# A change to a kernel

A Trainium2 kernel in Tile. Each change is traced through the code before it is run; then its result is given, and at the end why.

## The inputs

From the reference program:

~~~python
D_MODEL = 1024
BATCH = 1
SEQ = 2048
DEPTH = 1
CHUNK = 64
POOL_WIDTH = 1024
POOL_WINDOWS = (2, 4, 8, 16)
POOL_GROUPS = len(POOL_WINDOWS)
POOL_GROUP_WIDTH = POOL_WIDTH // POOL_GROUPS
HGRN_WIDTH = 1024
HGRN_EXPAND = 128
HGRN_HEADS = HGRN_WIDTH // HGRN_EXPAND
HGRN_HEAD_V = HGRN_WIDTH // HGRN_HEADS
MIX_WIDTH = POOL_WIDTH + HGRN_WIDTH
IN_WIDTH = 2 * POOL_WIDTH + 4 * HGRN_WIDTH
EPS = 1e-6
kernel_name = "hybrid_pool_hgrn2_adaln_block"
_drawn_inputs = setup_inputs
def setup_inputs(seed: int = 0) -> dict:
    key = jax.random.key(seed)
    ks = jax.random.split(key, 12)
    f32 = jnp.float32
    x = jax.random.normal(ks[0], (BATCH, SEQ, D_MODEL), f32)
    c = jax.random.normal(ks[1], (BATCH, D_MODEL), f32)
    norm_pre_w = 1.0 + 0.05 * jax.random.normal(ks[2], (DEPTH, D_MODEL), f32)
    ada_w = 0.5 * D_MODEL ** -0.5 * jax.random.normal(ks[3], (DEPTH, D_MODEL, 3 * D_MODEL), f32)
    ada_b = 0.01 * jax.random.normal(ks[4], (DEPTH, 3 * D_MODEL), f32)
    w_in = D_MODEL ** -0.5 * jax.random.normal(ks[5], (DEPTH, D_MODEL, IN_WIDTH), f32)
    pool_w = POOL_GROUP_WIDTH ** -0.5 * jax.random.normal(
        ks[6], (DEPTH, POOL_GROUPS, POOL_GROUP_WIDTH, POOL_GROUP_WIDTH), f32)
    pool_scale = 1.0 + 0.05 * jax.random.normal(ks[7], (DEPTH, POOL_WIDTH), f32)
    hgrn_lower_bounds = 0.5 * jax.random.normal(ks[8], (DEPTH, HGRN_WIDTH), f32)
    hgrn_norm_w = 1.0 + 0.05 * jax.random.normal(ks[9], (DEPTH, HGRN_HEAD_V), f32)
    w_out = MIX_WIDTH ** -0.5 * jax.random.normal(ks[10], (DEPTH, MIX_WIDTH, D_MODEL), f32)
    norm_post_w = 1.0 + 0.05 * jax.random.normal(ks[11], (DEPTH, D_MODEL), f32)
    return {"x": x, "c": c, "norm_pre_w": norm_pre_w, "ada_w": ada_w, "ada_b": ada_b,
            "w_in": w_in, "pool_w": pool_w, "pool_scale": pool_scale,
            "hgrn_lower_bounds": hgrn_lower_bounds, "hgrn_norm_w": hgrn_norm_w,
            "w_out": w_out, "norm_post_w": norm_post_w}
def setup_inputs(seed=0):
    import zlib
    import numpy as np
    out = dict(_drawn_inputs(seed))
    spreads = {}
    factors = {'ada_b': 4.513, 'pool_scale': 5.579, 'hgrn_norm_w': 4.362, 'norm_post_w': 3.601}
    for name, (base, spread) in spreads.items():
        noise = np.random.default_rng([zlib.crc32(name.encode()), seed]).standard_normal(out[name].shape)
        drawn = base * np.exp(spread * noise) if base else spread * noise
        out[name] = __import__('jax').numpy.asarray(drawn.astype(out[name].dtype))
    for name, factor in factors.items():
        out[name] = (out[name] * factor).astype(out[name].dtype)
    return out
~~~

## The kernel

This version passes the check below.

~~~python
from contextlib import nullcontext
import numpy as np
import concourse.bacc as bacc
import concourse.bass as bass
from concourse import mybir
from concourse.bass_utils import run_bass_kernel_spmd
from concourse.masks import make_identity
from concourse.tile import TileContext
F32 = mybir.dt.float32
F32R = mybir.dt.float32r
BF16 = mybir.dt.bfloat16
U8 = mybir.dt.uint8
AF = mybir.ActivationFunctionType
ALU = mybir.AluOpType
PSUM = bass.MemoryType.PSUM
DRAM = bass.MemoryType.DRAM
P = 128
D = 1024
KB = D // P
KH = KB // 2
T = 2048
DEPTH = 1
HALF = 1024
BLK = 512
C = 128
NC_ = BLK // C
HEADS = 8
WINDOWS = (2, 4, 8, 16)
GW = 256
EPS = 1e-6
U0, G0, Q0, F0, V0, H0 = 0, 1024, 2048, 3072, 4096, 5120
MB = 16
L_ = 16
def view(ap, offset, dims):
    return bass.AP(tensor=ap.tensor, offset=ap.offset + offset, ap=[ap.ap[0]] + [list(d) for d in dims])
def build(nc, tc, a):
    w_in = a["w_in"][0].rearrange("(k p) n -> p k n", p=P)
    w_out = a["w_out"][0].rearrange("(k p) n -> p k n", p=P)
    ada_w = a["ada_w"][0].rearrange("(p j) n -> p j n", j=KB)
    x = a["x"][0]
    out = a["out"][0]
    with tc.tile_pool(name="dram", bufs=1, space=DRAM) as dram, \
            tc.tile_pool(name="const", bufs=1) as cp, \
            tc.tile_pool(name="big", bufs=1) as big, \
            tc.tile_pool(name="psum", bufs=1, space=PSUM) as pp:
        wup = dram.tile([D, D], F32, name="wup")
        mix = dram.tile([T // P, P, MB, P], F32, name="mix")
        hsd = dram.tile([8, P, KH, BLK], F32, name="hsd")
        gnrow = dram.tile([1, D], F32, name="gnrow")
        def s_tile(name, shape=(P, 2, BLK), dt=F32R):
            return big.tile(list(shape), dt, name=name, tag="s", bufs=28)
        def w_tile(name):
            return big.tile([P, 2, BLK], F32R, name=name, tag="w", bufs=6)
        def raw_tile(name, shape, dt=F32):
            return big.tile(shape, dt, name=name, tag="raw", bufs=2)
        def bank(tag, shape=(P, BLK)):
            bufs = {"mm": 3, "lv": 2, "o": 1, "kv": 1, "tp": 1}[tag]
            return pp.tile(list(shape), F32, name="ps_" + tag, tag="ps_" + tag, bufs=bufs)
        ident = cp.tile([P, P], F32, name="ident")
        make_identity(nc, ident)
        ones_r = cp.tile([P, P], F32R, name="ones_r")
        ones = ones_r.bitcast(F32)
        nc.vector.memset(ones, 1.0)
        mhalf = cp.tile([P, 4], F32, name="mhalf")
        nc.vector.memset(mhalf, -0.5)
        rc = cp.tile([P, 4, 16], F32, name="rc")
        for g, w in enumerate(WINDOWS):
            for t in range(w - 1):
                nc.gpsimd.memset(rc[:, g, t:t + 1], float(np.float32(w) / np.float32(t + 1)))
        accs = []
        for i in range(2):
            t_ = cp.tile([P, NC_, C], F32, name=f"attn{i}")
            d_ = cp.tile([P, NC_, 32], F32, name=f"diag{i}")
            nc.gpsimd.memset(t_, 0.0)
            nc.gpsimd.memset(d_, 0.0)
            accs.append((t_, d_))
        state = [cp.tile([P, P], F32, name=f"state{h}") for h in range(HEADS)]
        halo = cp.tile([P, KB, L_], F32, name="halo")
        nc.gpsimd.memset(halo, 0.0)
        vec = cp.tile([P, 64], F32, name="vec")
        af = cp.tile([P, KB], F32, name="af")
        lb = cp.tile([P, KB], F32, name="lb")
        omlb = cp.tile([P, KB], F32, name="omlb")
        def rstd_of(ss, n, inv):
            nc.gpsimd.tensor_scalar(ss, ss, inv, EPS, ALU.mult, ALU.add)
            nc.gpsimd.tensor_tensor(ss, ss, mhalf[:, 0:n], ALU.pow)
        loads = []
        def load(dst, src):
            with tc.issue_after(loads[-1]) if loads else nullcontext():
                loads.append(nc.sync.dma_start(dst, src).ins)
        def modulate(eng, dst, src, k):
            if eng is nc.scalar:
                nc.scalar.activation(dst, src, AF.Identity, scale=af[:, k:k + 1], bias=sh[:, k:k + 1])
            else:
                eng.tensor_scalar(dst, src, af[:, k:k + 1], sh[:, k:k + 1], ALU.mult, ALU.add)
        def part(hi, lo, raw):
            nc.scalar.copy(hi, raw)
            nc.vector.tensor_tensor(lo, raw, hi.bitcast(F32), ALU.subtract)
        wsp_cm = tc.tile_pool(name="wsp", bufs=1)
        wsp = wsp_cm.__enter__()
        ws_cm = tc.tile_pool(name="ws", bufs=1)
        ws = ws_cm.__enter__()
        def short(name, tag, bufs=1, n=BLK, pool=None):
            return (pool or wsp).tile([P, n], F32, name=name, tag=tag, bufs=bufs)
        masks = {0: cp.tile([P, P], U8, name="mask0"), 1: cp.tile([P, 64], U8, name="mask1")}
        nc.vector.tensor_copy(masks[0], ident)
        nc.vector.tensor_copy(masks[1], ident.rearrange("p (n two) -> p n two", two=2)[:, :, 0])
        mt = wsp.tile([P, 64], F32, name="mt", tag="hx", bufs=1)
        for m in (2, 4, 8, 16):
            n = 64 // m
            mv = mt.rearrange("p (n m) -> p n m", m=m)
            nc.gpsimd.memset(mt, 1.0)
            nc.gpsimd.affine_select(out=mv, in_=mv, compare_op=ALU.is_ge, fill=0.0, base=0,
                                    pattern=[[-2 * m, n], [0, m]], channel_multiplier=1)
            nc.gpsimd.affine_select(out=mv, in_=mv, compare_op=ALU.is_ge, fill=0.0, base=m - 1,
                                    pattern=[[2 * m, n], [0, m]], channel_multiplier=-1)
            masks[m] = cp.tile([P, 16], U8, name=f"mask{m}")
            for q in range(4):
                qs = slice(q * 32, (q + 1) * 32)
                nc.vector.tensor_copy(masks[m][qs], mt[qs, q * 16:(q + 1) * 16])
        wup_v = wup.rearrange("(k p) n -> p k n", p=P)
        names = ("A11", "S1", "S2", "A12", "S3", "S4", "A22")
        S = {}
        stage = {(b, h): [s_tile("xn", dt=F32) for _ in range(2)] for b in range(2) for h in range(2)}
        stage[1, 1][1] = ws.tile([P, 2, BLK], F32, name="xn", tag="qk", bufs=3)
        def operand(raws):
            r = []
            for raw in raws:
                hi, lo = s_tile("hi"), s_tile("lo")
                for k in range(2):
                    part(hi[:, k], lo[:, k], raw[:, k])
                    r.append((hi[:, k], lo[:, k]))
            return r
        def fold_pool(g):
            raw = raw_tile("wraw", [P, KB, GW])
            load(raw, w_in[:, :, U0 + g * GW:U0 + (g + 1) * GW])
            pw = ws.tile([P, 2, GW], F32, name="pw", tag="f", bufs=2)
            load(pw, a["pool_w"][0, g].rearrange("(b p) n -> p b n", p=P))
            pwh = ws.tile([P, 2, GW], F32R, name="pwh", tag="v", bufs=2)
            pwl = ws.tile([P, 2, GW], F32R, name="pwl", tag="g", bufs=2)
            nc.gpsimd.tensor_copy(pwh, pw)
            nc.gpsimd.tensor_tensor(pwl, pw, pwh.bitcast(F32), ALU.subtract)
            wuT = {}
            wo = [s_tile("wo", (P, 4, GW), F32) for _ in range(2)]
            for k4 in range(0, KB, 4):
                for b in range(2):
                    ps = bank("lv")
                    for k in range(4):
                        nc.tensor.transpose(ps[:, k * P:(k + 1) * P], raw[:, k4 + k, b * P:(b + 1) * P], ident)
                    w = wuT[b, k4] = w_tile("wuT")
                    part(w[:, 0], w[:, 1], ps)
                for k2 in range(k4, k4 + 4, 2):
                    ps = bank("mm", (P, 2, GW))
                    for k in range(2):
                        ds = slice((k2 - k4 + k) * P, (k2 - k4 + k + 1) * P)
                        for b in range(2):
                            w = wuT[b, k4]
                            nc.tensor.matmul(ps[:, k], w[:, 0, ds], pwh[:, b], start=b == 0, stop=False)
                            nc.tensor.matmul(ps[:, k], w[:, 0, ds], pwl[:, b], start=False, stop=False)
                            nc.tensor.matmul(ps[:, k], w[:, 1, ds], pwh[:, b], start=False, stop=b == 1)
                    nc.scalar.copy(wo[k4 // 4][:, k2 - k4:k2 - k4 + 2], ps)
            def store():
                for k4 in range(2):
                    nc.sync.dma_start(wup_v[:, k4 * 4:k4 * 4 + 4, g * GW:(g + 1) * GW], wo[k4])
            return store
        ct = cp.tile([P, KB], F32, name="ct")
        load(ct, a["c"][0].rearrange("(p j) -> p j", j=KB))
        rows = wsp.tile([P, P], F32, name="rows", tag="w0", bufs=1)
        nc.vector.memset(rows, 0.0)
        nc.scalar.dma_start(rows[0:8], a["norm_pre_w"][0].rearrange("(k p) -> k p", p=P))
        nc.scalar.dma_start(rows[8:32], a["ada_b"][0].rearrange("(k p) -> k p", p=P))
        nc.scalar.dma_start(rows[32:40], a["hgrn_lower_bounds"][0].rearrange("(k p) -> k p", p=P))
        nc.scalar.dma_start(rows[40:48], a["pool_scale"][0].rearrange("(k p) -> k p", p=P))
        nc.scalar.dma_start(rows[48:49], a["hgrn_norm_w"])
        b0 = cp.tile([P, KB], F32, name="b0")
        mx = cp.tile([P, KB], F32, name="mx")
        sm = cp.tile([P, KB], F32, name="sm")
        vps = bank("tp", (P, P))
        nc.tensor.transpose(vps, rows, ident)
        nc.vector.tensor_copy(vec, vps[:, 0:64])
        nc.vector.tensor_copy(b0, vec[:, 32:40])
        nc.vector.tensor_copy(mx, b0)
        nc.vector.tensor_tensor(b0, b0, mx, ALU.subtract)
        nc.scalar.activation(b0, b0, AF.Exp)
        nc.vector.tensor_copy(sm, b0)
        nc.vector.reciprocal(sm, sm)
        nc.vector.tensor_tensor(sm, b0, sm, ALU.mult)
        nc.vector.tensor_tensor(lb, sm, sm, ALU.subtract)
        nc.vector.tensor_scalar(omlb, lb, -1.0, 1.0, ALU.mult, ALU.add)
        sc = cp.tile([P, KB], F32, name="sc")
        nc.scalar.activation(sc, ct, AF.Sigmoid)
        nc.vector.tensor_tensor(sc, sc, ct, ALU.mult)
        acc = [ws.tile([P, D], F32, name="acc", tag="qk", bufs=3) for _ in range(2)]
        def ada_part(half, j0):
            for j in range(j0, j0 + 2):
                t_ = s_tile("ada", (P, D), F32)
                load(t_, ada_w[:, j, half * D:(half + 1) * D])
                with tc.high_priority():
                    if j == 0:
                        nc.vector.tensor_scalar(acc[half], t_, sc[:, 0:1], None, ALU.mult)
                    else:
                        nc.vector.scalar_tensor_tensor(acc[half], t_, sc[:, j:j + 1], acc[half], ALU.mult, ALU.add)
        def first_x(s):
            xt = [s_tile("xt", (P, D), F32) for _ in range(2)]
            for i in range(2):
                load(xt[i], x[s * 256 + i * P:s * 256 + (i + 1) * P])
            with tc.high_priority():
                ss = wsp.tile([P, 2], F32, name="ss", tag="ss", bufs=4)
                for i in range(2):
                    junk = wsp.tile([P, D], BF16, name="junk", tag="wh", bufs=1)
                    nc.scalar.activation(junk, xt[i], AF.Square, accum_out=ss[:, i:i + 1])
                rstd_of(ss, 2, 1.0 / D)
                for i in range(2):
                    nc.vector.tensor_scalar(xt[i], xt[i], ss[:, i:i + 1], None, ALU.mult)
                for k in range(0, KB, 2):
                    ps = bank("kv" if k % 4 else "tp", (P, 2, 2 * P))
                    for kk in range(2):
                        for i in range(2):
                            nc.tensor.transpose(ps[:, kk, i * P:(i + 1) * P], xt[i][:, (k + kk) * P:(k + kk + 1) * P], ident)
                    nc.scalar.copy(stage[s // 2, k // KH][k % KH // 2][:, :, s % 2 * 256:(s % 2 + 1) * 256], ps)
        folded = [fold_pool(0), fold_pool(1)]
        ada_part(1, 0)
        ada_part(1, 2)
        folded.append(fold_pool(2))
        first_x(0)
        ada_part(1, 4)
        ada_part(1, 6)
        first_x(1)
        ada_part(0, 0)
        ada_part(0, 2)
        first_x(2)
        folded.append(fold_pool(3))
        first_x(3)
        ada_part(0, 4)
        ada_part(0, 6)
        mod = bank("o", (P, 2, KB))
        sh = cp.tile([P, KB], F32, name="sh")
        with tc.high_priority():
            for half in (1, 0):
                for k in range(KB):
                    nc.tensor.matmul(mod[:, half, k:k + 1], acc[half][:, k * P:(k + 1) * P], ones[:, 0:1],
                                     start=True, stop=True)
                if half:
                    nc.vector.tensor_tensor(af, mod[:, 1], vec[:, 16:24], ALU.add)
                    nc.vector.scalar_tensor_tensor(af, af, 1.0, vec[:, 0:8], ALU.add, ALU.mult)
                else:
                    nc.vector.tensor_tensor(sh, mod[:, 0], vec[:, 8:16], ALU.add)
        def granule(parts, ld=nc.sync.dma_start):
            raw = raw_tile("wraw", [P, KB, 2 * P])
            for i, (src, c0) in enumerate(parts):
                ld(raw[:, :, i * P:(i + 1) * P], src[:, :, c0:c0 + P])
            B11, B12 = raw[:, 0:KH, 0:P], raw[:, 0:KH, P:]
            B21, B22 = raw[:, KH:, 0:P], raw[:, KH:, P:]
            T1 = big.tile([P, KH, P], F32, name="T1", tag="tt", bufs=1)
            def put(src):
                w = w_tile("w")
                wv = w.rearrange("p s (k n) -> p s k n", n=P)
                part(wv[:, 0], wv[:, 1], src)
                return wv
            r = [put(B11)]
            nc.gpsimd.tensor_tensor(T1, B12, B11, ALU.subtract)
            r.append(put(T1))
            nc.gpsimd.tensor_tensor(B12, B22, B12, ALU.subtract)
            nc.gpsimd.tensor_tensor(B11, B22, T1, ALU.subtract)
            r.append(put(B11))
            r.append(put(B21))
            r.append(put(B12))
            r.append(put(B22))
            nc.gpsimd.tensor_tensor(B21, B21, B11, ALU.subtract)
            r.append(put(B21))
            return r
        def product(ps, w, s, start):
            for k in range(KH):
                for a_, b_ in ((0, 0), (0, 1), (1, 0)):
                    nc.tensor.matmul(ps, w[:, a_, k], s[k][b_], start=start and k == a_ == b_ == 0,
                                     stop=k == KH - 1 and a_ == 1, skip_group_check=not start)
        def quad(W, c12, c21, c22):
            X, Z, Y = bank("mm"), bank("mm"), bank("mm")
            product(X, W[0], S["A11"], True)
            with tc.high_priority():
                nc.scalar.copy(c21, X)
            product(Z, W[1], S["S1"], True)
            with tc.high_priority():
                nc.scalar.copy(c22, Z)
                nc.gpsimd.tensor_tensor(c22, c22, c21, ALU.add)
            product(Y, W[2], S["S2"], True)
            with tc.high_priority():
                nc.vector.tensor_tensor(c12, Y, c21, ALU.add)
            product(X, W[3], S["A12"], False)
            product(Y, W[4], S["S3"], False)
            with tc.high_priority():
                nc.vector.tensor_tensor(c22, Y, c22, ALU.add)
            product(Z, W[5], S["S4"], False)
            with tc.high_priority():
                nc.vector.tensor_tensor(c12, Z, c12, ALU.add)
            product(Y, W[6], S["A22"], False)
            with tc.high_priority():
                nc.vector.tensor_tensor(c21, Y, c21, ALU.add)
            return X
        def first_sums():
            engines = {(0, 0): (nc.vector, nc.scalar), (1, 0): (nc.scalar, nc.vector), (1, 1): (nc.vector, nc.gpsimd),
                       (0, 1): (nc.gpsimd, nc.scalar)}
            for q in ((0, 0), (1, 0), (1, 1), (0, 1)):
                for k in range(KH):
                    t_ = stage[q][k // 2][:, k % 2]
                    modulate(engines[q][k % 2], t_, t_, q[1] * KH + k)
                if q == (0, 0):
                    S["A11"] = operand(stage[q])
            A11, A12, A21, A22 = stage[0, 0], stage[0, 1], stage[1, 0], stage[1, 1]
            S1 = [s_tile("s1", dt=F32) for _ in range(2)]
            for j in range(2):
                for k in range(2):
                    nc.vector.tensor_tensor(S1[j][:, k], A21[j][:, k], A22[j][:, k], ALU.add)
                    nc.gpsimd.tensor_tensor(A21[j][:, k], A11[j][:, k], A21[j][:, k], ALU.subtract)
                    nc.vector.tensor_tensor(A11[j][:, k], S1[j][:, k], A11[j][:, k], ALU.subtract)
            S["S1"] = operand(S1)
            S["S2"] = operand(A11)
            S["A12"] = operand(A12)
            for j in range(2):
                for k in range(2):
                    nc.gpsimd.tensor_tensor(A12[j][:, k], A12[j][:, k], A11[j][:, k], ALU.subtract)
            S["S3"] = operand(A21)
            S["S4"] = operand(A12)
            S["A22"] = operand(A22)
        def second_sums(i):
            n = P // 2
            xt = wsp.tile([P, D], F32, name="x1", tag="x1", bufs=1)
            for b in range(2):
                t = HALF + b * BLK + i * n
                nc.sync.dma_start(xt[b * n:(b + 1) * n], x[t:t + n])
            ss = wsp.tile([P, 1], F32, name="ss1", tag="ss1", bufs=2)
            junk = wsp.tile([P, D], BF16, name="junk", tag="wh", bufs=1)
            nc.scalar.activation(junk, xt, AF.Square, accum_out=ss)
            rstd_of(ss, 1, 1.0 / D)
            nc.vector.tensor_scalar(xt, xt, ss, None, ALU.mult)
            for k in range(0, KH, 2):
                ps = bank("tp", (P, 4, P))
                hc = short("hc", "hx").rearrange("p (k j t) -> p k j t", k=2, t=n)
                hs = short("hs", "og", 3).rearrange("p (k j t) -> p k j t", k=2, t=n)
                for j in range(4):
                    kk = k + j // 2 + j % 2 * KH
                    nc.tensor.transpose(ps[:, j], xt[:, kk * P:(kk + 1) * P], ident)
                    to = hc[:, j // 2, j % 2 * 2:j % 2 * 2 + 2].rearrange("p b t -> p (b t)")
                    modulate(nc.scalar if j % 2 else nc.vector, to, ps[:, j], kk)
                A11, A21, A12, A22 = (hc[:, :, j] for j in range(4))
                S1, S2, S3, S4 = (hs[:, :, j] for j in range(4))
                nc.gpsimd.tensor_tensor(S1, A21, A22, ALU.add)
                nc.gpsimd.tensor_tensor(S2, S1, A11, ALU.subtract)
                nc.gpsimd.tensor_tensor(S3, A11, A21, ALU.subtract)
                nc.gpsimd.tensor_tensor(S4, A12, S2, ALU.subtract)
                for j, t_ in ((0, hc), (4, hs)):
                    for kk in range(2):
                        nc.sync.dma_start(hsd[j:j + 4, :, k + kk, i * n:(i + 1) * n].rearrange("j p t -> p j t"), t_[:, kk])
        def load_sums():
            of = {"A11": 0, "A12": 2, "A22": 3, "S1": 4, "S2": 5, "S3": 6, "S4": 7}
            for n in names:
                raws = [s_tile("sum", dt=F32), raw_tile("sum", [P, 2, BLK]) if n == names[-1] else s_tile("sum", dt=F32)]
                for j, raw in enumerate(raws):
                    nc.sync.dma_start(raw, hsd[of[n], :, 2 * j:2 * j + 2])
                S[n] = operand(raws)
        def gate_row():
            gn = wsp.tile([P, D], F32, name="gn", tag="x1", bufs=1)
            for j in range(KB):
                t_ = ws.tile([P, D], F32, name="adag", tag="qk", bufs=3)
                nc.sync.dma_start(t_, ada_w[:, j, 2 * D:3 * D])
                if j == 0:
                    nc.vector.tensor_scalar(gn, t_, sc[:, 0:1], None, ALU.mult)
                else:
                    nc.vector.scalar_tensor_tensor(gn, t_, sc[:, j:j + 1], gn, ALU.mult, ALU.add)
            r_ = [ws.tile([P, D], F32, name="rowb", tag="qk", bufs=3)[0:1] for _ in range(2)]
            nc.sync.dma_start(r_[0], a["ada_b"][:, 2 * D:3 * D])
            nc.sync.dma_start(r_[1], a["norm_post_w"])
            for n in range(2):
                ns = slice(n * BLK, (n + 1) * BLK)
                ps = bank("lv")
                nc.tensor.matmul(ps, ones, gn[:, ns], start=True, stop=True)
                nc.vector.tensor_tensor(r_[0][:, ns], ps[0:1], r_[0][:, ns], ALU.add)
            nc.vector.tensor_tensor(r_[0], r_[0], r_[1], ALU.mult)
            nc.sync.dma_start(gnrow, r_[0])
        def store_mix(kb, t0, src):
            j = t0 // P
            nc.sync.dma_start(mix[j:j + NC_, :, kb].rearrange("j p t -> p j t"), src.rearrange("p (j t) -> p j t", t=P))
        def pool_block(kb, t0, ue, last_ue, gate, pre):
            g = kb // 2
            win = WINDOWS[g]
            L = win - 1
            nc.gpsimd.tensor_copy(ue[:, 0:L_], last_ue)
            s_ = short("s_", "w0", n=L_ + BLK)
            sg = short("sg", "og", 3)
            nc.scalar.activation(sg, gate, AF.Sigmoid)
            nc.vector.tensor_tensor(sg, gate, sg, ALU.mult)
            nc.vector.tensor_tensor(s_[:, 2:], ue[:, 2:], ue[:, 1:-1], ALU.add)
            d = 2
            while d < win:
                s2 = short("s2", "wh", n=L_ + BLK)
                lo_ = 2 * d
                nc.vector.tensor_tensor(s2[:, lo_:], s_[:, lo_:], s_[:, lo_ - d:-d], ALU.add)
                s_, d = s2, 2 * d
                if d < win:
                    s3 = short("s3", "w0", n=L_ + BLK)
                    lo_ = 2 * d
                    nc.vector.tensor_tensor(s3[:, lo_:], s_[:, lo_:], s_[:, lo_ - d:-d], ALU.add)
                    s_, d = s3, 2 * d
            if t0 == 0:
                nc.vector.tensor_tensor(s_[:, L_:L_ + L], s_[:, L_:L_ + L], rc[:, g, 0:L], ALU.mult)
            dd = s_[:, L_:]
            nc.vector.scalar_tensor_tensor(dd, dd, 1.0 / win, ue[:, L_:], ALU.mult, ALU.subtract)
            nc.vector.tensor_tensor(sg, sg, dd, ALU.mult)
            store_mix(kb, t0, sg)
        def pool_step(kb, base, W):
            ue = [short("ue", "vc", 2, L_ + BLK) for _ in range(2)]
            gx = short("gx", "hx")
            X = quad(W, ue[0][:, L_:], gx, ue[1][:, L_:])
            pool_block(kb, base, ue[0], halo[:, kb], X, None)
            pool_block(kb, base + BLK, ue[1], ue[0][:, BLK:], gx, None)
            nc.gpsimd.tensor_copy(halo[:, kb], ue[1][:, BLK:])
        def halves(t_, tag):
            n = t_.shape[1]
            wh = wsp.tile([P, n], F32R, name="wh", tag=tag, bufs=1)
            wl = wsp.tile([P, n], F32R, name="wl", tag="og", bufs=3)
            part(wh, wl, t_)
            return wh, wl
        def fq_step(hd, W):
            qk = [ws.tile([P, 2, BLK], F32, name="qk", tag="qk", bufs=3) for _ in range(2)]
            fs = [short("f", "f", 2, pool=ws) for _ in range(2)]
            X = quad(W, qk[0][:, 0], fs[1], qk[1][:, 0])
            nc.scalar.activation(fs[0], X, AF.Sigmoid)
            nc.scalar.activation(fs[1], fs[1], AF.Sigmoid)
            r = []
            for b in range(2):
                f, Q, K = fs[b], qk[b][:, 0], qk[b][:, 1]
                nc.scalar.activation(f, f, AF.Identity, scale=omlb[:, hd:hd + 1], bias=lb[:, hd:hd + 1])
                nc.vector.tensor_scalar(K, f, -1.0, 1.0, ALU.mult, ALU.add)
                tcn = short("tcn", "tcn", 2, pool=ws)
                td = ws.tile([P, NC_], F32, name="td", tag="td", bufs=4)
                tm = {1: f}
                o, src, n = 0, f, BLK
                while n > NC_:
                    sv = src.rearrange("p (n two) -> p n two", two=2)
                    n //= 2
                    dst = tcn[:, o:o + n] if n > NC_ else td
                    nc.gpsimd.tensor_tensor(dst, sv[:, :, 0], sv[:, :, 1], ALU.mult)
                    tm[BLK // n] = dst
                    src, o = dst, o + n
                r.append((qk[b], tm))
            return r
        def attn_unit(hd, b, qk, tm):
            attn, diag = accs[b]
            Q, K = qk[:, 0], qk[:, 1]
            f = tm[1]
            w0 = short("w0", "w0")
            nc.vector.tensor_tensor(w0, Q, K, ALU.mult)
            prods = [halves(w0, "wh")]
            nc.vector.tensor_tensor(Q, Q, f, ALU.mult)
            Qp, Kp = (t_.rearrange("p (n two) -> p n two", two=2) for t_ in (Q, K))
            w1 = short("w1", "w1", n=BLK // 2)
            nc.gpsimd.tensor_tensor(w1, Qp[:, :, 1], Kp[:, :, 0], ALU.mult)
            prods.append(halves(w1, "w1h"))
            def place(m, data):
                n = 16 // m
                dst = view(diag[:, 0, :], m, [(32, NC_), (2 * m, n), (1, m)])
                mk = view(masks[m][:, :], 0, [(0, NC_), (m, n), (1, m)])
                nc.vector.copy_predicated(dst, mk, view(data, 0, [(16, NC_), (m, n), (1, m)]))
            def update(m):
                n = BLK // (2 * m)
                tv = tm[m]
                if m == 1:
                    dst = view(Q, 1, [(BLK - 1, 2), (2, n)])
                    t_ = view(tv[:, 0:1], 0, [(1, 2), (2, n)])
                else:
                    dst = view(Q, m, [(BLK - m, 2), (2 * m, n), (1, m)])
                    t_ = view(tv[:, 0:1], 0, [(1, 2), (2, n), (0, m)])
                nc.vector.tensor_tensor(dst, dst, t_, ALU.mult)
            update(1)
            for m in (2, 4, 8, 16):
                ps = bank("lv", (P, NC_ * 16))
                for c in range(NC_):
                    for q in range(4):
                        t = c * C + q * 32
                        nc.tensor.matmul(ps[q * 32:(q + 1) * 32, c * 16:(c + 1) * 16], K[:, t:t + 32],
                                         view(Q, t + m, [(2 * m, 16 // m), (1, m)]), start=True, stop=True)
                place(m, ps)
                update(m)
            for q in range(4):
                eng = nc.vector.tensor_copy if q % 2 else nc.scalar.copy
                qs = slice(q * 32, (q + 1) * 32)
                eng(attn[qs, :, qs], diag[qs])
            for (wh, wl), m in zip(prods, (0, 1)):
                n = wh.shape[1]
                ps = bank("lv", (P, NC_, n // NC_))
                pf = ps.rearrange("p c t -> p (c t)")
                nc.tensor.matmul(pf, ones_r, wh, start=True, stop=False)
                nc.tensor.matmul(pf, ones_r, wl, start=False, stop=True)
                dst = attn if m == 0 else view(attn[:, 0, :], 1, [(C, NC_), (2, 64)])
                nc.vector.copy_predicated(dst, view(masks[m][:, :], 0, [(0, NC_), (1, n // NC_)]), ps)
            ps = bank("lv", (P, NC_, 32))
            for c in range(NC_):
                for q in (0, 2):
                    t = c * C + q * 32
                    nc.tensor.matmul(ps[q * 32:(q + 1) * 32, c], K[:, t:t + 32], Q[:, t + 32:t + 64],
                                     start=True, stop=True)
            for q in (0, 2):
                eng = nc.vector.tensor_copy if q else nc.scalar.copy
                qs = slice(q * 32, (q + 1) * 32)
                eng(attn[qs, :, (q + 1) * 32:(q + 2) * 32], ps[qs])
            update(32)
            ps = bank("lv", (P, NC_, 64))
            for c in range(NC_):
                t = c * C
                nc.tensor.matmul(ps[0:64, c], K[:, t:t + 64], Q[:, t + 64:t + 128], start=True, stop=True)
            nc.scalar.copy(attn[0:64, :, 64:128], ps[0:64])
            update(64)
            ps = bank("tp", (P, NC_, P))
            for c in range(NC_):
                nc.tensor.transpose(ps[:, c], K[:, c * C:(c + 1) * C], ident)
            kd = ws.tile([P, NC_, P], F32, name="kd", tag="kd", bufs=2)
            nc.scalar.copy(kd, ps)
            return attn, Q, kd, tm[C]
        def hv_step(W):
            vc = [short("vc", "vc", 2, L_ + BLK) for _ in range(2)]
            gx = short("gx", "hx")
            X = quad(W, vc[0][:, 0:BLK], gx, vc[1][:, 0:BLK])
            r = []
            for b in range(2):
                pre = gx if b else X
                g = short("g", "g", 2, pool=ws)
                nc.scalar.activation(g, pre, AF.Sigmoid)
                nc.vector.tensor_tensor(g, pre, g, ALU.mult)
                ps = bank("tp", (P, NC_, P))
                for c in range(NC_):
                    nc.tensor.transpose(ps[:, c], vc[b][:, c * C:(c + 1) * C], ident)
                v = ws.tile([P, NC_, P], F32, name="v", tag="v", bufs=2)
                nc.scalar.copy(v, ps)
                r.append((v, g))
            return r
        def out_unit(hd, t0, attn, Q, kd, td, v, g):
            first = t0 == 0
            kv = bank("kv", (P, NC_, P))
            for c in range(NC_):
                nc.tensor.matmul(kv[:, c], kd[:, c], v[:, c], start=True, stop=True)
            sx = ws.tile([P, NC_ - 1, P], F32, name="sx", tag="sx", bufs=1)
            st = state[hd]
            ops = bank("o", (P, NC_, P))
            for c in range(NC_):
                s_in = st if c == 0 else sx[:, c - 1]
                s_out = st if c == NC_ - 1 else sx[:, c]
                zero = first and c == 0
                nc.tensor.matmul(ops[:, c], attn[:, c], v[:, c], start=True, stop=zero)
                if not zero:
                    nc.tensor.matmul(ops[:, c], Q[:, c * C:(c + 1) * C], s_in, start=False, stop=True)
                    nc.vector.scalar_tensor_tensor(s_out, s_in, td[:, c:c + 1], kv[:, c], ALU.mult, ALU.add)
                else:
                    nc.vector.tensor_copy(s_out, kv[:, c])
            og = short("og", "og", 3).rearrange("p (c v) -> p c v", v=P)
            ss = ws.tile([P, NC_], F32, name="ss", tag="ss", bufs=4)
            for c in range(NC_):
                nc.scalar.activation(og[:, c], ops[:, c], AF.Square, accum_out=ss[:, c:c + 1])
            rstd_of(ss, NC_, 1.0 / P)
            nc.vector.tensor_tensor(og, ops, view(ss, 0, [(1, NC_), (0, P)]), ALU.mult)
            ps = bank("tp", (P, NC_, P))
            for c in range(NC_):
                nc.tensor.transpose(ps[:, c], og[:, c], ident)
            nc.vector.tensor_tensor(g, ps.rearrange("p c t -> p (c t)"), g, ALU.mult)
            store_mix(KB + hd, t0, g)
        w_res = {}
        def load_w_out(i):
            raw = raw_tile("woraw", [P, 2, D])
            nc.sync.dma_start(raw, w_out[:, 2 * i:2 * i + 2])
            for j in range(2):
                k = 2 * i + j
                s = vec[:, 40 + k:41 + k] if k < KB else vec[:, 48:49]
                for n in range(2):
                    ns = slice(n * BLK, (n + 1) * BLK)
                    w = s_tile("wout") if i < 7 else w_tile("wout")
                    nc.scalar.activation(w[:, 0], raw[:, j, ns], AF.Copy, scale=s)
                    nc.vector.scalar_tensor_tensor(w[:, 1], raw[:, j, ns], s, w[:, 0].bitcast(F32), ALU.mult, ALU.subtract)
                    w_res[k, n] = w[:, 0], w[:, 1]
        fin = []
        mixes = []
        gnb = []
        def load_mix(t):
            mp = fin[0].tile([P, MB, P], F32, name="mp", tag="mp", bufs=1)
            nc.sync.dma_start(mp, mix[t])
            hi = fin[0].tile([P, MB, P], F32R, name="mix_hi", tag="hi", bufs=2)
            lo = fin[0].tile([P, MB, P], F32R, name="mix_lo", tag="lo", bufs=1)
            for k in range(0, MB, 8):
                part(hi[:, k:k + 8], lo[:, k:k + 8], mp[:, k:k + 8])
            return hi, lo
        steps = []
        for half in range(2):
            for hd in range(HEADS):
                steps.append((half, "fq", hd))
                steps.append((half, "hv", hd))
                if half == 0 and hd >= 1:
                    steps.append((half, "pool", hd - 1))
                if half == 1 and hd >= 2:
                    steps.append((half, "pool", hd - 2))
            steps += [(half, "pool", KB - 1)] if half == 0 else [(half, "pool", KB - 2), (half, "pool", KB - 1)]
        def columns(step):
            half, what, n = step
            if what == "fq":
                return (w_in, F0 + n * P), (w_in, Q0 + n * P)
            if what == "hv":
                return (w_in, H0 + n * P), (w_in, V0 + n * P)
            return (w_in, G0 + n * P), (wup_v, n * P)
        W = granule(columns(steps[0]), load)
        with tc.issue_after(loads[-1]):
            for store in folded:
                store()
        with tc.high_priority():
            first_sums()
        pending = []
        for i, step in enumerate(steps):
            half, what, n = step
            base = half * HALF
            if i and steps[i - 1][0] != half:
                load_sums()
            nxt = granule(columns(steps[i + 1])) if i + 1 < len(steps) else None
            if what == "fq":
                fq = fq_step(n, W)
                pending = [attn_unit(n, b, *fq[b]) for b in range(2)]
            elif what == "hv":
                vg = hv_step(W)
                for b in range(2):
                    out_unit(n, base + b * BLK, *pending[b], *vg[b])
            else:
                pool_step(n, base, W)
            if half == 0 and what != "fq" and 2 <= n < 6:
                second_sums(2 * (n - 2) + (what == "pool"))
            if half == 0 and what == "pool" and n == 6:
                gate_row()
            W = nxt
            if half == 1 and what == "hv" and n == HEADS - 1:
                ws_cm.__exit__(None, None, None)
                fin_cm = tc.tile_pool(name="fin", bufs=1)
                fin.append(fin_cm.__enter__())
        mixes.append(load_mix(0))
        for i in range(MB // 2):
            load_w_out(i)
        mixes.append(load_mix(1))
        gn = w_tile("gnb").bitcast(F32).rearrange("p s n -> p (s n)")
        nc.sync.dma_start(gn, gnrow[0].partition_broadcast(P))
        for t in range(T // P):
            ts = slice(t * P, (t + 1) * P)
            final = t == T // P - 1
            xt = wsp.tile([P, D], F32, name="xf", tag="x1", bufs=1)
            nc.sync.dma_start(xt, x[ts])
            hi, lo = mixes.pop(0)
            yb = [bank("mm"), bank("lv")]
            todo = [(k, a_, s, n) for k in range(MB) for a_, s in ((hi, 0), (hi, 1), (lo, 0)) for n in range(2)]
            if final:
                todo.sort(key=lambda q_: q_[3])
            for k, a_, s, n in todo:
                nc.tensor.matmul(yb[n], a_[:, k], w_res[k, n][s],
                                 start=k == 0 and a_ is hi and s == 0, stop=k == MB - 1 and a_ is lo)
            if t + 2 < T // P:
                mixes.append(load_mix(t + 2))
            ss = wsp.tile([P, 2], F32, name="ssy", tag="ss", bufs=4)
            ot = big.tile([P, D], F32, name="ot", tag="raw", bufs=2)
            for n in range(2):
                ns = slice(n * BLK, (n + 1) * BLK)
                nc.scalar.activation(ot[:, ns], yb[n], AF.Square, accum_out=ss[:, n:n + 1])
            nc.vector.tensor_tensor(ss[:, 0:1], ss[:, 0:1], ss[:, 1:2], ALU.add)
            rstd_of(ss[:, 0:1], 1, 1.0 / D)
            for n in range(2):
                ns = slice(n * BLK, (n + 1) * BLK)
                nc.vector.scalar_tensor_tensor(ot[:, ns], yb[n], ss[:, 0:1], gn[:, ns], ALU.mult, ALU.mult)
                nc.vector.tensor_tensor(ot[:, ns], ot[:, ns], xt[:, ns], ALU.add)
                if final:
                    nc.sync.dma_start(out[ts, ns], ot[:, ns])
            if not final:
                nc.sync.dma_start(out[ts], ot)
        fin_cm.__exit__(None, None, None)
        wsp_cm.__exit__(None, None, None)
def kernel(x, c, norm_pre_w, ada_w, ada_b, w_in, pool_w, pool_scale,
           hgrn_lower_bounds, hgrn_norm_w, w_out, norm_post_w):
    arrays = dict(x=x, c=c, norm_pre_w=norm_pre_w, ada_w=ada_w, ada_b=ada_b, w_in=w_in, pool_w=pool_w,
                  pool_scale=pool_scale, hgrn_lower_bounds=hgrn_lower_bounds, hgrn_norm_w=hgrn_norm_w,
                  w_out=w_out, norm_post_w=norm_post_w)
    arrays = {k: np.ascontiguousarray(np.asarray(v)) for k, v in arrays.items()}
    nc = bacc.Bacc("TRN2", target_bir_lowering=False, num_devices=1, dynamic_dma_scratch_size=1024)
    a = {k: nc.dram_tensor(k, v.shape, mybir.dt.from_np(v.dtype), kind="ExternalInput").ap()
         for k, v in arrays.items()}
    a["out"] = nc.dram_tensor("out_0_dram", arrays["x"].shape, F32, kind="ExternalOutput").ap()
    with TileContext(nc, schedule_with_timeline_sim=True) as tc:
        build(nc, tc, a)
    r = run_bass_kernel_spmd(nc, [arrays], core_ids=[0])
    return r.results[0]["out_0_dram"]
~~~

## The check

Each version is built for the chip and then run in the instruction-level simulator with its race detector on. The run must end, and the outputs must be finite and agree with the reference within bounds. A version can fail by a data race, a semaphore race, a deadlock, NaN or inf, wrong values, a read of memory that it has not written, or a refusal by the build. The simulator fills memory that was never written with NaN and refuses most reads of bytes that still belong to an earlier tile. Tile gives a tile its slot at its first write; tiles of one tag take their slots in the order in which the code first writes them, while other ready work may be reordered; a deadlock over slots is found when the kernel is built. The race detector takes semaphore waits and drains, with what follows from them, as order. Queue order serves between TensorE's matmuls and transposes, except in the row-tile case below; on another engine it does not order a compute instruction's write after an earlier compute instruction's read, whatever the distance. It also counts as data races, when nothing orders them, two engines on one PSUM bank and 32-partition quadrant, reads included; two matmuls from different row tiles of one tiling mode into one bank and quadrant; and two Pool instructions in which different Q7 cores both read or both write the same 16 partitions, the cores being counted from each operand's start partition. A wait on an engine's compute instruction covers its earlier compute instructions. Most reads of SBUF or PSUM bytes last written under another tensor's name are refused, padding included.

## Change 1, to the kernel above

~~~diff
--- before.py
+++ after.py
@@ -105,7 +105,7 @@
         masks = {0: cp.tile([P, P], U8, name="mask0"), 1: cp.tile([P, 64], U8, name="mask1")}
         nc.vector.tensor_copy(masks[0], ident)
         nc.vector.tensor_copy(masks[1], ident.rearrange("p (n two) -> p n two", two=2)[:, :, 0])
-        mt = wsp.tile([P, 64], F32, name="mt", tag="hx", bufs=1)
+        mt = wsp.tile([P, 64], F32, name="mt", tag="hx", bufs=2)
         for m in (2, 4, 8, 16):
             n = 64 // m
             mv = mt.rearrange("p (n m) -> p n m", m=m)
@@ -333,24 +333,26 @@
             nc.scalar.activation(junk, xt, AF.Square, accum_out=ss)
             rstd_of(ss, 1, 1.0 / D)
             nc.vector.tensor_scalar(xt, xt, ss, None, ALU.mult)
-            for k in range(0, KH, 2):
-                ps = bank("tp", (P, 4, P))
-                hc = short("hc", "hx").rearrange("p (k j t) -> p k j t", k=2, t=n)
-                hs = short("hs", "og", 3).rearrange("p (k j t) -> p k j t", k=2, t=n)
-                for j in range(4):
-                    kk = k + j // 2 + j % 2 * KH
-                    nc.tensor.transpose(ps[:, j], xt[:, kk * P:(kk + 1) * P], ident)
-                    to = hc[:, j // 2, j % 2 * 2:j % 2 * 2 + 2].rearrange("p b t -> p (b t)")
-                    modulate(nc.scalar if j % 2 else nc.vector, to, ps[:, j], kk)
-                A11, A21, A12, A22 = (hc[:, :, j] for j in range(4))
-                S1, S2, S3, S4 = (hs[:, :, j] for j in range(4))
-                nc.gpsimd.tensor_tensor(S1, A21, A22, ALU.add)
-                nc.gpsimd.tensor_tensor(S2, S1, A11, ALU.subtract)
-                nc.gpsimd.tensor_tensor(S3, A11, A21, ALU.subtract)
-                nc.gpsimd.tensor_tensor(S4, A12, S2, ALU.subtract)
-                for j, t_ in ((0, hc), (4, hs)):
-                    for kk in range(2):
-                        nc.sync.dma_start(hsd[j:j + 4, :, k + kk, i * n:(i + 1) * n].rearrange("j p t -> p j t"), t_[:, kk])
+            for k4 in range(0, KH, 2):
+                ps = bank("tp", (P, 2, 2, P))
+                for k in range(2):
+                    for j in range(2):
+                        kk = k4 + k + j * KH
+                        nc.tensor.transpose(ps[:, k, j], xt[:, kk * P:(kk + 1) * P], ident)
+                for k in range(2):
+                    hc = short("hc", "hc", n=2 * P).rearrange("p (j t) -> p j t", t=n)
+                    hs = short("hs", "hs", n=2 * P).rearrange("p (j t) -> p j t", t=n)
+                    for j in range(2):
+                        to = hc[:, 2 * j:2 * j + 2].rearrange("p b t -> p (b t)")
+                        modulate(nc.scalar if j else nc.vector, to, ps[:, k, j], k4 + k + j * KH)
+                    A11, A21, A12, A22 = (hc[:, j] for j in range(4))
+                    S1, S2, S3, S4 = (hs[:, j] for j in range(4))
+                    nc.gpsimd.tensor_tensor(S1, A21, A22, ALU.add)
+                    nc.gpsimd.tensor_tensor(S2, S1, A11, ALU.subtract)
+                    nc.gpsimd.tensor_tensor(S3, A11, A21, ALU.subtract)
+                    nc.gpsimd.tensor_tensor(S4, A12, S2, ALU.subtract)
+                    for j, t_ in ((0, hc), (4, hs)):
+                        nc.sync.dma_start(hsd[j:j + 4, :, k4 + k, i * n:(i + 1) * n].rearrange("j p t -> p j t"), t_)
         def load_sums():
             of = {"A11": 0, "A12": 2, "A22": 3, "S1": 4, "S2": 5, "S3": 6, "S4": 7}
             for n in names:
@@ -409,7 +411,7 @@
             store_mix(kb, t0, sg)
         def pool_step(kb, base, W):
             ue = [short("ue", "vc", 2, L_ + BLK) for _ in range(2)]
-            gx = short("gx", "hx")
+            gx = short("gx", "hx", 2)
             X = quad(W, ue[0][:, L_:], gx, ue[1][:, L_:])
             pool_block(kb, base, ue[0], halo[:, kb], X, None)
             pool_block(kb, base + BLK, ue[1], ue[0][:, BLK:], gx, None)
@@ -453,7 +455,7 @@
             prods = [halves(w0, "wh")]
             nc.vector.tensor_tensor(Q, Q, f, ALU.mult)
             Qp, Kp = (t_.rearrange("p (n two) -> p n two", two=2) for t_ in (Q, K))
-            w1 = short("w1", "w1", n=BLK // 2)
+            w1 = short("w1", "w0", n=BLK // 2)
             nc.gpsimd.tensor_tensor(w1, Qp[:, :, 1], Kp[:, :, 0], ALU.mult)
             prods.append(halves(w1, "w1h"))
             def place(m, data):
@@ -510,15 +512,10 @@
                 nc.tensor.matmul(ps[0:64, c], K[:, t:t + 64], Q[:, t + 64:t + 128], start=True, stop=True)
             nc.scalar.copy(attn[0:64, :, 64:128], ps[0:64])
             update(64)
-            ps = bank("tp", (P, NC_, P))
-            for c in range(NC_):
-                nc.tensor.transpose(ps[:, c], K[:, c * C:(c + 1) * C], ident)
-            kd = ws.tile([P, NC_, P], F32, name="kd", tag="kd", bufs=2)
-            nc.scalar.copy(kd, ps)
-            return attn, Q, kd, tm[C]
+            return attn, qk, tm[C]
         def hv_step(W):
             vc = [short("vc", "vc", 2, L_ + BLK) for _ in range(2)]
-            gx = short("gx", "hx")
+            gx = short("gx", "hx", 2)
             X = quad(W, vc[0][:, 0:BLK], gx, vc[1][:, 0:BLK])
             r = []
             for b in range(2):
@@ -533,8 +530,14 @@
                 nc.scalar.copy(v, ps)
                 r.append((v, g))
             return r
-        def out_unit(hd, t0, attn, Q, kd, td, v, g):
+        def out_unit(hd, t0, attn, qk, td, v, g):
             first = t0 == 0
+            Q, K = qk[:, 0], qk[:, 1]
+            ps = bank("tp", (P, NC_, P))
+            for c in range(NC_):
+                nc.tensor.transpose(ps[:, c], K[:, c * C:(c + 1) * C], ident)
+            kd = ws.tile([P, NC_, P], F32, name="kd", tag="kd", bufs=1)
+            nc.scalar.copy(kd, ps)
             kv = bank("kv", (P, NC_, P))
             for c in range(NC_):
                 nc.tensor.matmul(kv[:, c], kd[:, c], v[:, c], start=True, stop=True)
@@ -579,12 +582,12 @@
         mixes = []
         gnb = []
         def load_mix(t):
-            mp = fin[0].tile([P, MB, P], F32, name="mp", tag="mp", bufs=1)
-            nc.sync.dma_start(mp, mix[t])
             hi = fin[0].tile([P, MB, P], F32R, name="mix_hi", tag="hi", bufs=2)
             lo = fin[0].tile([P, MB, P], F32R, name="mix_lo", tag="lo", bufs=1)
             for k in range(0, MB, 8):
-                part(hi[:, k:k + 8], lo[:, k:k + 8], mp[:, k:k + 8])
+                mp = fin[0].tile([P, 8, P], F32, name="mp", tag="mp", bufs=1)
+                nc.sync.dma_start(mp, mix[t][:, k:k + 8])
+                part(hi[:, k:k + 8], lo[:, k:k + 8], mp)
             return hi, lo
         steps = []
         for half in range(2):
~~~

### Trace

1. Hunks in order.
- `mt`: tag `hx` in `wsp`, bufs 1 to 2.
- `second_sums`: `tp` tile shaped `(P, 2, 2, P)`, four transposes first; `hc` and `hs` become 256-column tiles under new tags `hc`, `hs` (bufs 1); one DMA to `hsd` per tile.
- `pool_step`: `gx` under `hx`, bufs 2.
- `attn_unit`: `w1` moves from tag `w1` to `w0` (bufs 1).
- `attn_unit`: the K transposes and `kd` are removed; `qk` is returned.
- `hv_step`: `gx` under `hx`, bufs 2.
- `out_unit`: K transposes into `tp`, `kd` with bufs 1.
- `load_mix`: `mp` becomes two `[P, 8, P]` tiles per call, bufs 1.

2. Tag `hx`. Its remaining users are `mt` and the two `gx`, and all three say 2. `hc` has left the tag, so the counts agree.

3. Indices in `second_sums`. `n = 64`, `KH = 4`. For `k4 = 0`, `kk = k4 + k + j * KH` gives (k,j) = (0,0)→0, (0,1)→4, (1,0)→1, (1,1)→5; for `k4 = 2` it gives 2, 6, 3, 7. The old loop gave 0, 4, 1, 5 and 2, 6, 3, 7. `modulate` is called with the same expression, so `af` and `sh` columns match the transposed block. `ps` holds 4 × 128 fp32, 2048 bytes, one bank, and each transpose writes its own 128 columns. Columns 0:64 of a transpose are tokens of block b = 0, columns 64:128 those of b = 1. `hc[:, 0:2]` is thus A11, A21 and `hc[:, 2:4]` is A12, A22, the order unpacked by `A11, A21, A12, A22`. All four quarters of `hc` and of `hs` are written before their DMA. The destination `hsd[j:j + 4, :, k4 + k, ...]` rearranges to (128, 4, 64), the shape of `t_`. `k4 + k` runs 0 to 3 and `i` runs 0 to 7, covering 512 columns, so `load_sums` reads only written bytes.

4. Engines and slots in `second_sums`. Do VectorE and ScalarE meet on the `tp` bank? Both read one tile, and Tile serialises two engines on one bank of a tensor; the writers all precede them by data dependence. Can `tp` (one slot) close a cycle with `hc`? The `hc` of k = 1 needs the `hc` of k = 0 released, which takes four GpSimd instructions and a DMA. Those need only an `hs` slot, freed by the previous `hs` DMA. None of them needs `tp`. The GpSimd operands are SBUF tiles starting at partition 0 over 128 partitions, so each Q7 core keeps its own 16 partitions.

5. `w1` under tag `w0`. The single slot is held by `w0` until `halves(w0, "wh")` has done `nc.scalar.copy(hi, raw)` and the subtract into `wl`. These need the `wh` slot and an `og` slot. The earlier `wh` is freed by the previous unit's `matmul(pf, ones_r, wh, ...)`, which depends on nothing in this unit. A unit holds two of three `og` slots, and `hs` no longer competes there. `update(1)` overwrites Q after `w1` has read it, a tracked dependence; `w0` does not depend on `update(1)`. `halves(w1, "w1h")` reads 256 columns, exactly those written under `w1`. The chain is longer but has no loop.

6. Moved K transposes. The last write to K is in `update(64)`, whose view spans Q and K; nothing writes `qk[b]` between `attn_unit` and `out_unit`, so `kd` receives the same values. `qk` was already live until `out_unit` through Q, so at most two of three `qk` slots are held across `hv_step`. The call `out_unit(n, base + b * BLK, *pending[b], *vg[b])` now passes attn, qk, td, v, g, matching the signature. The `tp` order per head is v0, v1, K0, og0, K1, og1; each is emptied by one copy or multiply. `kd` of b = 1 needs `kd` of b = 0 released by the four `kv` matmuls, which come earlier in the code and need only `v`. The removed block carried waits on K and `tp` only, and both reappear with the moved lines.

7. `load_mix`. `mix[t][:, k:k + 8]` is (128, 8, 128), equal to `mp`. With `lo` at one slot, can the chain block? For t = 0 both halves pass through `mp` freely. For t = 1 the first half writes `hi` at once; its `lo` write needs `lo(0)` released by the matmuls of t = 0, and the second `mp` follows that. The matmuls of t = 0 need `hi(0)`, `lo(0)` and `w_res`, not `mp(1)`. At t = 7, `load_mix(9)` needs `hi(7)` free, the last `mp(8)` free (after `lo(7)` is released) and `lo(8)` free (after the matmuls of t = 8). At t = 13 the last call, `load_mix(15)`, has the same pattern. Counting by the t that `load_mix(t)` is given, every edge points to an earlier t or to earlier work of the same t.

8. SBUF space per partition, tiles padded to 32 bytes. The Trainium skill, page "SBUF — State Buffer", gives 224 KiB, 229376 bytes, per partition; the kernel sets `dynamic_dma_scratch_size=1024`, leaving 228352.
- `big`: s 28 × 4096 = 114688, w 24576, raw 16384, tt 2048; total 157696.
- `cp`: ident 512, ones 512, mhalf 32, rc 256, attn 4096, diag 1024, state 4096, halo 512, vec 256, masks 128 + 64 + 128, nine 32-byte vectors 288; total 11904.
- `wsp` after: hx 4096, w0 2112, ss 128, wh 2112, x1 4096, ss1 64, og 6144, vc 4224, w1h 1024, hc 1024, hs 1024; total 26048 (before 22976).
- `ws` after: qk 12288, f, v, g, tcn 4096 each, td 128, kd 2048, sx 1536, ss 128; total 32512 (before 34560).
- `fin` after: mp 4096, hi 16384, lo 8192; total 28672.

With `ws` open the sum is 157696 + 11904 + 26048 + 32512 = 228160, which is 192 bytes under 228352. The passing version summed to 227136. With `fin` open the sum is 224320, well inside; the old 8192-byte `mp` would have given 228416, 64 bytes over. The body of `make_identity` and any further reserve of the builder are not printed. PSUM stays at 3 + 2 + 1 + 1 + 1 = 8 banks.

9. Weighing. The values are preserved by steps 3 and 6, every new tile is fully written under its own name before it is read, and no slot chain closes on itself. The main exposure is the 192-byte margin of step 8, where an unprinted reserve would bring a refusal at build; a slot deadlock ranks second. The riskiest new access is the write of `w1` into the single `w0` slot, closed by `prods = [halves(w0, "wh")]`, which finishes all reads of `w0` without needing `w1`. On the printed lines the version is expected to pass.

Verdict before the run: it passes the check (chance of passing: 70 in 100).

### Result

The version passed the check.

## Why change 1 passed

A near version deadlocked:

~~~text
DeadlockException: Deadlock detected!
Tile x1_3812 (needed by I-3813, InstDMACopy from kernel.py::330) is waiting for a slot of tag 'x1' (without tag= or offset=, a tile's tag is its name) of pool 'wsp' (bufs=1); all of that tag's slots are held by x1_2985.
Tile ps_tp_1509 (needed by I-1510, InstMatmult from kernel.py::533) is waiting for a slot of tag 'ps_tp' (without tag= or offset=, a tile's tag is its name) of pool 'psum' (bufs=1); all of that tag's slots are held by ps_tp_1373.
[cut]
~~~

From that version to this one:

~~~diff
--- before.py
+++ after.py
@@ -513,10 +513,5 @@
             nc.scalar.copy(attn[0:64, :, 64:128], ps[0:64])
             update(64)
-            ps = bank("tp", (P, NC_, P))
-            for c in range(NC_):
-                nc.tensor.transpose(ps[:, c], K[:, c * C:(c + 1) * C], ident)
-            kd = ws.tile([P, NC_, P], F32, name="kd", tag="kd", bufs=1)
-            nc.scalar.copy(kd, ps)
-            return attn, Q, kd, tm[C]
+            return attn, qk, tm[C]
         def hv_step(W):
             vc = [short("vc", "vc", 2, L_ + BLK) for _ in range(2)]
@@ -536,6 +531,12 @@
                 r.append((v, g))
             return r
-        def out_unit(hd, t0, attn, Q, kd, td, v, g):
+        def out_unit(hd, t0, attn, qk, td, v, g):
             first = t0 == 0
+            Q, K = qk[:, 0], qk[:, 1]
+            ps = bank("tp", (P, NC_, P))
+            for c in range(NC_):
+                nc.tensor.transpose(ps[:, c], K[:, c * C:(c + 1) * C], ident)
+            kd = ws.tile([P, NC_, P], F32, name="kd", tag="kd", bufs=1)
+            nc.scalar.copy(kd, ps)
             kv = bank("kv", (P, NC_, P))
             for c in range(NC_):
~~~

The riskiest place is `kd` dropping to `bufs=1` beside the single `tp` slot. The deciding rule is Tile's slot rule applied to the code's order, not a skill page: tiles of one tag are first written in code order, and a slot frees after its tile's last access, read or write.

In the near version both `attn_unit` calls ran before `hv_step`. `kd` of b = 0 held its slot until `matmul(kv[:, c], kd[:, c], v[:, c], ...)`, which needs `v`. The transposes for `v` need `tp`. `tp` held the K transposes of b = 1, whose `nc.scalar.copy(kd, ps)` needed the `kd` slot. The cycle closes.

The message fits: `ps_tp_1509` waits on `ps_tp_1373` and is needed by line 533, which by the diff's line numbers is the `v` transpose in `hv_step`. In code order the `tp` tile before the first such transpose is K of b = 1. The wait for `kd` is not in the printed part of the message; it follows from the code. The `x1` wait is likely downstream, because its transposes need `tp`. The build found the cycle, so no program reached a chip. The original kernel was protected by `bufs=2`.

Here `kd` is written inside `out_unit`, after both `v` tiles are written, and the `kv` matmuls follow directly. The `tp` order is v0, v1, K0, og0, K1, og1, so `kd` of b = 0 is released without needing K1. Keeping two `kd` slots would sum to 230208 bytes against 228352 (not run). The pass is a simulator result only.

The trace in hindsight. Step 6 decided it: the `tp` order and the release of `kd`. Step 9 named `w1` as riskiest, but the near run points to `kd`.

False statements:
- Step 4, "the writers all precede them by data dependence": each `modulate` reads the output of one transpose only; Tile's ordering of two engines on one bank keeps it apart from the other three.
- Step 5, "freed by the previous unit's `matmul`": `junk` and `s2` share `wh`; before head 3, b = 0, of the first half, the holder is `junk`.
- Step 6, "need only `v`": they also need `kd` and the single `kv` slot.
- Step 6, "waits on K and `tp` only": the copy also waited for a `kd` slot.

None changes the outcome. The sums of step 8 recount correctly (228160, margin 192). That step rested on assumed 32-byte padding and the unprinted `make_identity`; the pass settles that the space fits and no slot cycle exists.

To carry over. When a Tile tag is cut to one slot, check whether a second tile of that tag is written in code before the first tile's last reader. If it is, check whether that reader's inputs need a one-slot PSUM tag that the second write's source is holding.
